# A change to a kernel

A Trainium2 kernel in Tile. Each change is traced through the code before it is run; then its result is given, and at the end why.

## The inputs

From the reference program:

~~~python
D_MODEL = 1024
BATCH = 1
SEQ = 512
DEPTH = 1
DEC_BATCH = 8
DEC_SEQ = 4
PAST_LEN = 4096
PAGE_SIZE = 128
SSD_INNER = D_MODEL
SSD_HEAD_DIM = 64
SSD_HEADS = SSD_INNER // SSD_HEAD_DIM
SSD_GROUPS = 2
SSD_STATE = 64
SSD_CONV = 4
SSD_CONV_CH = SSD_INNER + 2 * SSD_GROUPS * SSD_STATE
MLSTM_INNER = D_MODEL
MLSTM_HEADS = 4
MLSTM_HEAD_DIM = MLSTM_INNER // MLSTM_HEADS
CHUNK = 128
D_FF = ((8 * D_MODEL // 3 + 255) // 256) * 256
FFN_CONV = 3
IN_SPLITS = (SSD_INNER, SSD_CONV_CH, SSD_HEADS, MLSTM_INNER, MLSTM_INNER, MLSTM_INNER,
             2 * MLSTM_HEADS, MLSTM_INNER, 2 * D_MODEL)
N_IN = SSD_INNER + SSD_CONV_CH + SSD_HEADS + 4 * MLSTM_INNER + 2 * MLSTM_HEADS + 2 * D_MODEL
ALPHA = (2 * DEPTH) ** 0.25
BETA = (8 * DEPTH) ** -0.25
EPS = 1e-5
kernel_name = "hybrid_ssd_mlstm_convffn_step"
_first_inputs = setup_inputs
_narrow_inputs = setup_inputs
~~~

The reference program's inputs, by name, type and shape:

~~~text
x_prompt: float32 [1, 512, 1024]
x_sample: float32 [8, 4, 1024]
state_ssd: float32 [1, 8, 16, 64, 64]
state_ssd_conv: float32 [1, 8, 3, 1280]
state_mlstm_c: float32 [1, 8, 4, 256, 256]
state_mlstm_n: float32 [1, 8, 4, 256]
state_mlstm_m: float32 [1, 8, 4]
state_ffn_conv: float32 [1, 8, 2, 5632]
w_in: float32 [1, 1024, 8472]
ssd_conv_w: float32 [1, 4, 1280]
ssd_conv_b: float32 [1, 1280]
ssd_dt_bias: float32 [1, 16]
ssd_a_log: float32 [1, 16]
ssd_d: float32 [1, 16]
ssd_norm_w: float32 [1, 1024]
mlstm_gate_b: float32 [1, 8]
mlstm_norm_w: float32 [1, 1024]
w_branch_a: float32 [1, 1024, 1024]
w_branch_b: float32 [1, 1024, 1024]
w_out: float32 [1, 1024, 1024]
ln1_g: float32 [1, 1024]
ln1_b: float32 [1, 1024]
ffn_w_up: float32 [1, 1024, 5632]
ffn_conv_w: float32 [1, 3, 5632]
ffn_conv_b: float32 [1, 5632]
ffn_w_down: float32 [1, 2816, 1024]
ln2_g: float32 [1, 1024]
ln2_b: float32 [1, 1024]
~~~

## The kernel

This version passes the check below. Parts that the changes do not touch are left out, as marked.

~~~python
from contextlib import ExitStack, contextmanager
import concourse.bass as bass
import concourse.tile as tile
from concourse import mybir
from concourse._compat import with_exitstack
F32 = mybir.dt.float32
F32R = mybir.dt.float32r
BF16 = mybir.dt.bfloat16
AF = mybir.ActivationFunctionType
ALU = mybir.AluOpType
PSUM = bass.MemoryType.PSUM
T = 544
TP = 512
HF = ((0, 272), (272, 544))
NB = 8
DFF = 2816
NF = DFF // 128
ALPHA = 2.0 ** 0.25
EPS = 1e-5
BIG = 2.0 ** 100
_P = {}
_n = 0
for _name, _w in (
    ("rb", 1), ("cw", 40), ("cb", 10), ("dd", 8), ("nw", 8), ("mw", 8),
    ("g1", 8), ("b1", 8), ("g2", 8), ("b2", 8), ("fw", 132), ("fb", 44),
    ("arow", 1), ("m0", 8),
):
    _P[_name] = (_n, _n + _w)
    _n += _w
NPRM = _n
_C = {}
_n = 0
for _name, _w in (
    ("ident", 128), ("tri", 128), ("tri32", 32), ("mean", 128), ("ones", 128), ("bm", 8),
    ("bmq", 256), ("sgn", 1), ("sela", 16), ("selm", 4), ("selg", 128), ("m8", 8), ("g2", 2),
    ("rg", 64),
):
    _C[_name] = (_n, _n + _w)
    _n += _w
NCON = _n
@with_exitstack
def hybrid_step(ctx: ExitStack, tc: tile.TileContext, h):
    nc = tc.nc
    V, S, G, PE = nc.vector, nc.scalar, nc.gpsimd, nc.tensor
    con = ctx.enter_context(tc.tile_pool(name="con", bufs=1))
    wp = ctx.enter_context(tc.tile_pool(name="wp", bufs=2))
    kt = ctx.enter_context(tc.tile_pool(name="kt", bufs=1))
    pmm = ctx.enter_context(tc.tile_pool(name="pmm", bufs=4, space=PSUM))
    pms = ctx.enter_context(tc.tile_pool(name="pms", bufs=4, space=PSUM))
    def xt(name, dt=F32R):
        return kt.tile([128, T], dt, tag="x", name=name, bufs=16)
    def yt(shape, name, dt=F32):
        return kt.tile(shape, dt, tag="y", name=name, bufs=32)
    def qt(shape, name, dt=F32):
        return kt.tile(shape, dt, tag="q", name=name, bufs=12)
    def mm_ps(name="mm"):
        return pmm.tile([128, 512], F32, tag="mm", name=name)
    def ps(name="ps"):
        return pms.tile([128, 512], F32, tag="ps", name=name)
    def split(hi, lo, src, scale=None):
        if scale is None:
            S.copy(hi, src)
            V.tensor_sub(lo, src, hi.bitcast(F32))
        else:
            S.activation(hi, src, AF.Copy, scale=scale)
            V.scalar_tensor_tensor(lo, src, scale, hi.bitcast(F32), ALU.mult, ALU.subtract)
    def w_tiles():
        raw = wp.tile([128, 1024], F32, tag="raw", name="wraw", bufs=3)
        wh = wp.tile([128, 1024], F32R, tag="wh", name="wh", bufs=2)
        wl = wp.tile([128, 1024], F32R, tag="wl", name="wl", bufs=2)
        return raw, wh, wl
    side = []
    def aside(pieces, rate=1):
        side.append((pieces, rate))
    def load_w(src, n=1024, share=False):
        with tc.high_priority(offset=1000000):
            out = load_w_(src, n, share)
        for _ in range(side[0][1] if side else 0):
            if next(side[0][0], None) is None:
                side.pop(0)
                break
        return out
    def flush():
        while side:
            for _ in side.pop(0)[0]:
                pass
    @contextmanager
    def behind_weights():
        with tc.issue_after(last_split[0].ins), tc.issue_after(last_split[1].ins):
            yield
    last_split = [None, None]
    def load_w_(src, n, share):
        raw, wh, wl = w_tiles()
        nc.sync.dma_start(out=raw[:, :n], in_=src)
        last_split[0] = S.copy(wh[:, :n], raw[:, :n])
        m = 768 if share else n
        last_split[1] = V.tensor_sub(wl[:, :m], raw[:, :m], wh[:, :m].bitcast(F32))
        if m < n:
            G.tensor_sub(wl[:, m:n], raw[:, m:n], wh[:, m:n].bitcast(F32))
        return wh, wl
    def gemm_k(psl, w0, w1, x, first, last, halves=(0, 1)):
        xh, xl = x
        for p, hf in zip(psl, halves):
            a, b = HF[hf]
            PE.matmul(p[:, :272], w0, xh[:, a:b], start=first, stop=False)
            PE.matmul(p[:, :272], w0, xl[:, a:b], start=False, stop=False)
        for p, hf in zip(psl, halves):
            a, b = HF[hf]
            PE.matmul(p[:, :272], w1, xh[:, a:b], start=False, stop=last)
    def gemm(srcs, X, halves=(0, 1), share=False, bank=None):
        if not isinstance(srcs, list):
            srcs = [(srcs, 8)]
        psl = [(bank or mm_ps)() for _ in halves]
        kk = 0
        for src, nk in srcs:
            wh, wl = load_w(src, nk * 128, share)
            for k in range(nk):
                c = slice(k * 128, k * 128 + 128)
                gemm_k(psl, wh[:, c], wl[:, c], X[kk], kk == 0, kk == len(X) - 1, halves)
                kk += 1
        return psl
    epsc = con.tile([128, 4], F32, name="epsc")
# ... lines 123 to 131 left out
    X = []
    psf = [[mm_ps(), mm_ps()] for _ in range(2)] + [[ps(), ps()] for _ in range(2)]
    prm = con.tile([128, NPRM], F32, name="prm")
    cst = con.tile([128, NCON], F32, name="cst")
# ... lines 136 to 161 left out
    def P(name, i=None, n=1):
        a, b = _P[name]
        return prm[:, a:b] if i is None else prm[:, a + i : a + i + n]
    def C(name):
        a, b = _C[name]
        return cst[:, a:b]
    ident = C("ident")
    sela = con.tile([64, 16], F32R, name="sela")
    V.tensor_copy(sela, C("sela")[0:64])
    selw = con.tile([64, 4], F32R, name="selw")
    V.tensor_copy(selw, C("selm")[0:64])
    selm = con.tile([64, 4], F32R, name="selm")
    V.tensor_scalar(selm, C("selm")[0:64], -1.0, None, ALU.mult)
    identb = con.tile([128, 128], BF16, name="identb")
    V.tensor_copy(identb, ident)
    mneg32 = con.tile([128, 16, 32], BF16, name="mneg32")
    V.memset(mneg32, 0.0)
    V.tensor_scalar(
        mneg32[0:32], C("tri32")[0:32].unsqueeze(1).to_broadcast([32, 16, 32]), BIG, -BIG,
        ALU.mult, ALU.add,
    )
    w1 = h["w1"]
    OFF = dict(z=0, xs=8, q=15, k=23, v=31, o=39, ga=47, gb=55)
    mixp = ExitStack()
    big = mixp.enter_context(tc.tile_pool(name="big", bufs=1))
    work = mixp.enter_context(tc.tile_pool(name="work", bufs=1))
    def w2(shape, name, dt=F32):
        return work.tile(shape, dt, tag="w2", name=name, bufs=5)
    def w4(shape, name, dt=F32):
        return work.tile(shape, dt, tag="w4", name=name, bufs=3)
    def vmt(shape, name, dt=F32):
        return work.tile(shape, dt, tag="vm", name=name, bufs=1)
    def tiny(shape, name, dt=F32):
        return work.tile(shape, dt, tag="tiny", name=name, bufs=6)
    tm = big.tile([128, 5, 128], F32, name="tm")
    mHL = big.tile([64, T], F32R, name="mHL")
    wHL = big.tile([64, T], F32R, name="wHL")
    wcb = big.tile([128, 4, 12], F32, name="wcb")
    wse = big.tile([32, 4], F32, name="wse")
    dend = big.tile([32, 16], F32, name="dend")
    mo = big.tile([36, 9], F32, name="mo")
    smp = big.tile([128, 24, 32], F32, name="smp")
    def hl(dst, src, a):
        n = a.stop - a.start
        G.memset(dst.bitcast(F32), 0.0)
        S.copy(dst[0:n], src[a])
        (V if a.start else G).tensor_sub(dst[32 : 32 + n], src[a], dst[0:n].bitcast(F32))
    R = slice(32, 36)
    def row(n, name):
        return qt([n, T], name)
    rmask = row(36, "rmask")
# ... lines 213 to 222 left out
    S.activation(ea, ea, AF.Exp, scale=-1.0)
# ... lines 224 to 231 left out
    rt = row(128, "rt")
    G.memset(rt, 0.0)
    V.tensor_copy(rt[0:16], sp[0:16])
    arow = tiny([16, 1], "arow")
    S.activation(arow, P("arow")[0:16], AF.Exp)
    dtar = ea
    V.tensor_scalar(dtar[0:16], sp[0:16], arow, -1.0, ALU.mult, ALU.mult)
    acs = row(16, "acs")
    V.tensor_tensor_scan(acs, rmask[0:16], dtar[0:16], 0.0, ALU.mult, ALU.add)
    ecs = row(16, "ecs")
    S.activation(ecs, acs, AF.Exp)
    V.tensor_scalar(rt[64:80], acs, -1.0, None, ALU.mult)
    aHL = qt([64, T], "aHL", F32R)
    hl(aHL, acs, slice(0, 16))
    eHL = qt([64, T], "eHL", F32R)
    hl(eHL, ecs, slice(0, 16))
    lf, bcu, gr = ea, w_, u
    V.tensor_scalar(lf[R], sp[R], -1.0, None, ALU.mult)
    V.tensor_tensor_scan(bcu[R], rmask[R], lf[R], 0.0, ALU.mult, ALU.add)
    V.tensor_copy(gr[R], u[64:68])
    V.tensor_sub(gr[R], gr[R], bcu[R])
    V.tensor_copy(rt[R], gr[R])
    V.tensor_copy(z0[R, 128:512:128], bcu[R, 127:511:128])
    V.memset(z0[R, 512:544:4], -BIG)
# ... lines 256 to 302 left out
    bt = yt([128, T], "bt")
    ct = yt([128, T], "ct")
    xs = [yt([128, T], "xs") for _ in range(8)]
# ... lines 306 to 340 left out
    pw = ps("pw")
# ... lines 342 to 344 left out
    for c in range(4):
        PE.transpose(pt[:, c * 128 : c * 128 + 128], rt[:, c * 128 : c * 128 + 128], ident)
    V.tensor_copy(tm[:, 0:4], pt.rearrange("p (c r) -> p c r", c=4))
    pt = ps("ptm")
    PE.transpose(pt[0:32, 0:128], rt[:, 512:544], ident)
    PE.transpose(pt[0:32, 128:256], ws, ident)
    V.tensor_copy(tm[0:32, 4], pt[0:32, 0:128])
    V.tensor_copy(wse, pt[0:32, 128 + 32 : 128 + 36])
    V.tensor_copy(dend, pt[0:32, 128 : 128 + 16])
    nc.gpsimd.dma_start(out=h["o_sconv"], in_=cvo)
    gps = (slice(0, 64), slice(64, 128))
    SM = slice(512, 544)
    selp = [yt([64, 4, 128], "selp", F32R) for _ in range(2)]
    for q in range(2):
        sr = yt([64, 4, 128], "selr")
        nc.scalar.dma_start(out=sr, in_=h["selp"][:, 4 * q : 4 * q + 4])
        V.tensor_copy(selp[q], sr)
    btok = yt([128, 4, 128], "btok")
    pb = ps("pb")
    for c in range(4):
        PE.transpose(pb[:, c * 128 : c * 128 + 128], bt[:, c * 128 : c * 128 + 128], ident)
    S.copy(btok, pb.rearrange("p (c n) -> p c n", c=4))
    cbm = []
    for g in range(2):
        pb = ps("pb")
        for c in range(4):
            tk = slice(c * 128, c * 128 + 128)
            PE.matmul(pb[:, tk], bt[gps[g], tk], ct[gps[g], tk], start=True, stop=True)
        cb_ = yt([128, 4, 128], "cbm")
        V.tensor_mul(
            cb_, pb.rearrange("p (c n) -> p c n", c=4), C("tri").unsqueeze(1).to_broadcast([128, 4, 128])
        )
        cbm.append(cb_)
    def ssd_pair(j):
        px = ps("px")
        for c in range(4):
            PE.transpose(px[:, c * 128 : c * 128 + 128], xs[j][:, c * 128 : c * 128 + 128], ident)
        xdt = w2([128, 4, 2, 64], "xdt")
        V.tensor_mul(
            xdt, px.rearrange("p (c i e) -> p c i e", c=4, i=2),
            tm[:, 0:4, j:16:8].unsqueeze(3).to_broadcast([128, 4, 2, 64]),
        )
        ld = []
        xdw = w2([128, 4, 2, 64], "xdw")
        for i in range(2):
            hd = 8 * i + j
            pl = ps("pl")
            p3 = pl.rearrange("p (c t) -> p c t", c=4)
            PE.matmul(
                pl, sela[0:48, hd : hd + 1].to_broadcast([48, 128]), aHL[0:48, 0:512],
                start=True, stop=True,
            )
            l_ = yt([128, 4, 128], "ld")
            for c in range(4):
                V.tensor_scalar(l_[:, c], p3[:, c], tm[:, c, 64 + hd : 65 + hd], 0.0, ALU.add, ALU.min)
            S.activation(l_, l_, AF.Exp)
            G.tensor_mul(xdw[:, :, i], xdt[:, :, i], l_[:, :, 127:128].to_broadcast([128, 4, 64]))
            V.tensor_mul(l_, l_, cbm[i])
            ld.append(l_)
        pe_ = ps("pe")
        PE.matmul(pe_, selp[j // 4][0:48, j % 4], eHL[0:48, 0:512], start=True, stop=True)
        ch = yt([128, 512], "ch")
        V.tensor_mul(ch[:, 128:512], pe_[:, 128:512], ct[:, 128:512])
        cd = tiny([128, 4], "cd")
        V.tensor_copy(cd, pe_[:, 127:512:128])
        pst = ps("pst")
        for c in range(4):
            for i in range(2):
                PE.matmul(
                    pst[gps[i], c * 64 : c * 64 + 64], btok[:, c, gps[i]], xdw[:, c, i],
                    start=True, stop=True,
                )
        hv = w2([128, 4, 64], "hv")
        V.tensor_copy(hv[:, 0], pst[:, 0:64])
        for c in range(1, 4):
            V.scalar_tensor_tensor(
                hv[:, c], hv[:, c - 1], cd[:, c : c + 1], pst[:, c * 64 : c * 64 + 64], ALU.mult, ALU.add
            )
        nc.gpsimd.dma_start(out=h["o_hp"][:, j], in_=hv[:, 3])
        py = ps("py")
        for c in range(4):
            tk = slice(c * 128, c * 128 + 128)
            for i in range(2):
                PE.matmul(py[gps[i], tk], xdt[:, c, i], ld[i][:, c], start=True, stop=c == 0)
            if c:
                for i in range(2):
                    PE.matmul(py[gps[i], tk], hv[gps[i], c - 1], ch[gps[i], tk], start=False, stop=True)
        V.scalar_tensor_tensor(xs[j][:, 0:512], xs[j][:, 0:512], P("dd", j), py, ALU.mult, ALU.add)
    for j in range(8):
        ssd_pair(j)
    def ssd_samples():
        h0 = []
        for b in range(8):
            t_ = yt([128, 8, 64], "h0")
            nc.sync.dma_start(out=t_, in_=h["h0"][b])
            h0.append(t_)
        btk = tiny([32, 128], "btk")
        pb0, pb1 = ps("pb0"), ps("pb1")
        PE.transpose(pb0[0:32, 0:128], bt[:, SM], ident)
# ... lines 444 to 446 left out
        cb_ = tiny([32, 2, 32], "cbs")
        for g in range(2):
            V.tensor_mul(cb_[:, g], (pb0, pb1)[g][0:32, 128:160], C("tri32")[0:32])
        xdt = w4([32, 8, 2, 64], "xdts")
        for q in range(2):
            px = ps("px")
            for j in range(4):
                PE.transpose(px[0:32, j * 128 : j * 128 + 128], xs[4 * q + j][:, SM], ident)
            for i in range(2):
                V.tensor_mul(
                    xdt[:, 4 * q : 4 * q + 4, i],
                    px[0:32].rearrange("p (j i e) -> p j i e", j=4, i=2)[:, :, i],
                    tm[0:32, 4, 8 * i + 4 * q : 8 * i + 4 * q + 4].unsqueeze(2).to_broadcast([32, 4, 64]),
                )
        acm = yt([64, 16, 32], "acm", F32R)
        V.tensor_mul(
            acm, aHL[:, SM].bitcast(F32).unsqueeze(1).to_broadcast([64, 16, 32]),
            sela.bitcast(F32).unsqueeze(2).to_broadcast([64, 16, 32]),
        )
        sd = yt([64, 16, 32], "sd", F32R)
        V.tensor_scalar(
            sd, sela.bitcast(F32).unsqueeze(2).to_broadcast([64, 16, 32]), -1.0, None, ALU.mult
        )
        on = yt([64, 128], "on", F32R)
        V.tensor_copy(on, C("ones")[0:64])
        am = yt([64, 128], "am", F32R)
        G.memset(am.bitcast(F32), 0.0)
        V.tensor_copy(am[:, 0:32], aHL[:, SM].bitcast(F32))
        pl = ps("pl")
        p3 = pl.rearrange("p (h t) -> p h t", h=16)
        PE.matmul(p3, on[0:48], acm[0:48], start=True, stop=False)
        PE.matmul(p3, am[0:48], sd[0:48], start=False, stop=False)
        PE.matmul(p3, identb, mneg32, start=False, stop=True)
        ld = yt([32, 16, 32], "lds")
        S.activation(ld, p3[0:32], AF.Exp)
        for g in range(2):
            V.tensor_mul(
                ld[:, 8 * g : 8 * g + 8], ld[:, 8 * g : 8 * g + 8],
                cb_[:, g].unsqueeze(1).to_broadcast([32, 8, 32]),
            )
        xw = w4([128, 2, 8, 64], "xw", F32R)
# ... lines 488 to 536 left out
        pe_ = ps("pe")
# ... lines 538 to 541 left out
        cd = tiny([128, 72], "cds")
        V.tensor_copy(cd, pe_[:, 0:72])
        cde = cd[:, 8:72].rearrange("p (k b) -> p k b", k=8)
        po = ps("po")
        for b in range(8):
# ... lines 547 to 551 left out
            pst = ps("pst")
# ... lines 553 to 559 left out
            nc.gpsimd.dma_start(out=h["o_hs"][b], in_=h0[b])
        yo = yt([128, 8, 64], "yo")
        V.tensor_mul(
            yo, po.rearrange("p (k e) -> p k e", k=8), cd[:, 0:8].unsqueeze(2).to_broadcast([128, 8, 64])
        )
        py = ps("py")
        rg = C("rg").rearrange("p (g t) -> p g t", g=2)
        for j in range(8):
            for i in range(2):
                o = py[gps[i], j * 32 : j * 32 + 32]
                PE.matmul(o, xdt[:, j, i], ld[:, 8 * i + j], start=True, stop=False)
                PE.matmul(o, yo[:, j], rg[:, i], start=False, stop=True)
        for j in range(8):
            V.scalar_tensor_tensor(
                xs[j][:, SM], xs[j][:, SM], P("dd", j), py[:, j * 32 : j * 32 + 32], ALU.mult, ALU.add
            )
    ssd_samples()
    def qkv_head(hd):
        out = []
        for s in range(3):
            for d in range(2):
                j = 2 * hd + d
                psl = gemm(w1[OFF["qkv"[s]] + j], X)
                t_ = qt([128, T], "qkv"[s])
                for p, (a, b) in zip(psl, HF):
                    S.copy(t_[:, a:b], p[:, :272])
                G.tensor_copy(smp[:, 8 * s + j], t_[:, SM])
                out.append(t_)
        return out[0:2], out[2:4], out[4:6]
    heads = [qkv_head(hd) for hd in range(2)]
    sq = yt([128, T], "sqsum")
    Y = []
# ... lines 592 to 605 left out
        split(yh, yl, xs[j], scale=P("nw", j))
        Y.append((yh, yl))
    rsa = big.tile([128, T], F32, name="rsa")
# ... lines 609 to 612 left out
    S.activation(rsa, rsa, AF.Exp, scale=-0.5)
    hmt = []
    def o_gate(js):
        for j in js:
            psl = gemm(w1[OFF["o"] + j], X)
            t_ = yt([128, T], "hmt")
            for p, (a, b) in zip(psl, HF):
                S.activation(t_[:, a:b], p[:, :272], AF.Tanh, scale=0.5)
            V.tensor_scalar(t_, t_, 1.0, P("mw", j), ALU.add, ALU.mult)
            hmt.append(t_)
    def normalise(num, n, tmc, ss, m):
# ... lines 624 to 631 left out
        V.tensor_mul(xx[:n], xx[:n], ss[:n])
        V.tensor_scalar(xx[:n], xx[:n], 1.0 / 256.0, EPS, ALU.mult, ALU.add)
        G.tensor_tensor(xx[:n], xx[:n], epsc[:n, 1:2].to_broadcast([n, m]), ALU.pow)
        V.tensor_mul(rr[:n], rr[:n], xx[:n])
        return rr
    def mlstm_head(hd, q, k, v):
        pwm = ps("pwm")
        p3 = pwm.rearrange("p (c t) -> p c t", c=4)
        PE.matmul(
            pwm, selm[0:36, hd : hd + 1].to_broadcast([36, 128]), mHL[0:36, 0:512], start=True, stop=True
        )
        wt = w2([128, 4, 128], "wt")
        for c in range(4):
            V.tensor_scalar(wt[:, c], p3[:, c], tm[:, c, 32 + hd : 33 + hd], 0.0, ALU.add, ALU.min)
        S.activation(wt, wt, AF.Exp)
        G.tensor_mul(wt, wt, C("tri").unsqueeze(1).to_broadcast([128, 4, 128]))
        pss = ps("pss")
        for c in range(4):
            tk = slice(c * 128, c * 128 + 128)
            for d in range(2):
                PE.matmul(pss[:, tk], k[d][:, tk], q[d][:, tk], start=d == 0, stop=d == 1)
# ... lines 653 to 669 left out
        for z in range(2):
# ... lines 671 to 680 left out
            for c in range(2):
                split(
                    th[:, c], tl[:, c], pk[:, c * 256 : c * 256 + 256], wk[:, 2 * z + c : 2 * z + c + 1]
                )
                kh.append(th[:, c])
                kl.append(tl[:, c])
            if z == 0:
                yield 1
        pw = ps("pw")
        PE.matmul(
            pw, selw[0:36, hd : hd + 1].to_broadcast([36, 128]), wHL[0:36, 0:512], start=True, stop=True
        )
        qp = [None]
        for c in range(1, 4):
            tk = slice(c * 128, c * 128 + 128)
            t_ = yt([128, 2, 2, 128], "qp", F32R)
            for d in range(2):
                V.tensor_mul(q[d][:, tk], q[d][:, tk], pw[:, tk])
                split(t_[:, d, 0], t_[:, d, 1], q[d][:, tk])
            qp.append(t_)
        yield 1
        num = w4([128, 4, 257], "num")
        ss = tiny([128, 4], "ss")
        cm = cp = None
        def product(p, terms):
            for i, ((ah, al), (bh, bl)) in enumerate(terms):
                last = i == len(terms) - 1
                PE.matmul(p, ah, bh, start=i == 0, stop=False)
                PE.matmul(p, ah, bl, start=False, stop=False)
                PE.matmul(p, al, bh, start=False, stop=last)
# ... lines 711 to 748 left out
    def mlstm_samples():
        tmc = tm[0:32, 4]
        pwm = ps("pwm")
        p3 = pwm[:, 0:128].rearrange("p (h t) -> p h t", h=4)
        PE.matmul(p3, identb, mneg32[:, 0:4], start=True, stop=False)
        for hd in range(4):
            PE.matmul(
                p3[:, hd], selm[0:36, hd : hd + 1].to_broadcast([36, 128]), mHL[0:36, SM],
                start=False, stop=hd == 3,
            )
        wt = tiny([32, 4, 32], "wts")
        for hd in range(4):
            S.activation(wt[:, hd], p3[0:32, hd], AF.Exp, bias=tmc[:, 32 + hd : 33 + hd])
        pss = ps("pss")
        for hd in range(4):
# ... lines 764 to 793 left out
        vst = w4([128, 4, 258], "vst", F32R)
        S.copy(vst[0:32], v1)
        S.copy(vst[32:64], v1)
        V.tensor_sub(vst[64:96], v1, vst[0:32].bitcast(F32))
        V.tensor_sub(vst[96:128], v1, vst[0:32].bitcast(F32))
        yield 1
        pw = ps("pw")
        for hd in range(4):
            PE.matmul(
                pw[:, hd * 32 : hd * 32 + 32], selw[0:36, hd : hd + 1].to_broadcast([36, 128]),
                wHL[0:36, SM], start=True, stop=True,
            )
        qs = w2([128, 4, 2, 32], "qs")
        V.tensor_mul(
            qs, smp[:, 0:8].rearrange("p (h d) t -> p h d t", h=4),
            pw[:, 0:128].rearrange("p (h t) -> p h t", h=4).unsqueeze(2).to_broadcast([128, 4, 2, 32]),
        )
        qp = [w2([128, 4, 2, 32], "qp", F32R) for _ in range(2)]
        split(qp[0], qp[1], qs)
        nums = [w2([32, 2, 257], "nums") for _ in range(2)]
        ss = tiny([128, 4], "ss")
        bmq = C("bmq").rearrange("p (b t) -> p b t", b=8)
        for hd in range(4):
# ... lines 817 to 865 left out
        for hd in range(4):
# ... lines 867 to 874 left out
    def branch_a(j):
        pg = gemm(w1[OFF["ga"] + j], X)
        t_ = yt([128, T], "av")
        for p, (a, b) in zip(pg, HF):
            S.activation(t_[:, a:b], p[:, :272], AF.Tanh, scale=0.5)
        V.scalar_tensor_tensor(t_, t_, 1.0, rsa, ALU.add, ALU.mult)
        pa = gemm(h["wa"][j], Y)
        for p, (a, b) in zip(pa, HF):
            V.tensor_mul(t_[:, a:b], t_[:, a:b], p[:, :272])
        av.append(t_)
# ... lines 885 to 887 left out
    for hd in (1, 2):
# ... lines 889 to 897 left out
    def gate_b(j):
        pg = gemm(w1[OFF["gb"] + j], X)
        t_ = qt([128, T], "gb")
        for p, (a, b) in zip(pg, HF):
            ins = S.activation(t_[:, a:b], p[:, :272], AF.Tanh, scale=0.5)
        gb.append(t_)
        return ins
# ... lines 905 to 908 left out
    H = []
# ... lines 910 to 913 left out
    M = []
# ... lines 915 to 922 left out
        pb = gemm(h["wb"][j], H)
# ... lines 924 to 931 left out
    fp = ffn.enter_context(tc.tile_pool(name="fp", bufs=1))
    def ft(shape, name):
        return fp.tile(shape, F32, tag="fw", name=name, bufs=12)
    def lt(name, bufs):
        return fp.tile([128, 272], F32, tag=name, name=name, bufs=bufs)
    table = "natural_log_exp_and_others"
    class Norm:
        def __init__(self, r, hf, emit, sums, n):
            self.n = n
            self.r, self.hf, self.emit = r, hf, emit
            self.split = emit is emit1
            self.sum, self.sq = (t[:, slice(*HF[hf])] for t in sums)
        def before(self, k):
            if k >= self.n:
                V.scalar_tensor_tensor(self.r[k], self.r[k], ALPHA, self.neg, ALU.mult, ALU.add)
        def tile(self, k, p):
            if k < self.n:
                V.scalar_tensor_tensor(self.r[k], self.r[k], ALPHA, p, ALU.mult, ALU.add)
                if k == 0:
                    G.tensor_copy(self.sum, self.r[0])
                else:
                    G.tensor_add(self.sum, self.sum, self.r[k])
                if k == self.n - 1:
                    self.centre()
            else:
                V.tensor_add(self.r[k], self.r[k], p)
                self.late(k)
        def centre(self):
            c = ps("pcen")[:, :272]
            PE.matmul(c, C("ones"), self.sum, start=True, stop=True)
            self.neg = self.sum
            V.tensor_scalar(self.neg, c, -1.0 / (128 * self.n), None, ALU.mult)
            for k in range(self.n):
                V.tensor_add(self.r[k], self.r[k], self.neg)
                s = self.sq if k == 0 else lt("lsq", 2)
                S.activation(s, self.r[k], AF.Square)
                if k:
                    G.tensor_add(self.sq, self.sq, s)
        def late(self, k):
            s = lt("lsq", 2)
            S.activation(s, self.r[k], AF.Square)
            if k == self.n:
                self.dl, self.va = ps("pdel")[:, :272], ps("pvar")[:, :272]
            PE.matmul(self.dl, C("mean"), self.r[k], start=k == self.n, stop=k == 7)
            if k < 7:
                G.tensor_add(self.sq, self.sq, s)
            else:
                PE.matmul(self.va, C("mean"), self.sq, start=True, stop=False)
                PE.matmul(self.va, C("mean"), s, start=False, stop=True)
# ... lines 981 to 999 left out
        def finish_aside(self, n):
            def pieces():
                it = self.finish(n)
                while True:
                    with behind_weights():
                        if next(it, None) is None:
                            return
                    yield 1
            aside(pieces())
        def finish_now(self):
            for _ in self.finish(8):
                pass
    JW, JD = 1, 7
    X1 = [(xt("x1h"), xt("x1l")) for _ in range(8)]
    def emit1(k, hf, x, rs):
        b = P("b1", k)
        V.scalar_tensor_tensor(x, x, P("g1", k), rs, ALU.mult, ALU.mult)
        hi, lo = (t[:, slice(*HF[hf])] for t in X1[k])
        S.activation(hi, x, AF.Identity, bias=b)
        V.scalar_tensor_tensor(lo, x, b, hi.bitcast(F32), ALU.add, ALU.subtract)
    def in_order(product, ln, n):
        for j in range(n):
            product(ln, j)
        for j in range(n, 8):
            product(ln[:1], j)
        ln[0].finish_aside(2 if n < 3 else 4)
        for j in range(n, 8):
            product(ln[1:], j)
        flush()
    def wo(lns, j):
        for ln in lns:
            ln.before(j)
        psl = gemm(h["wo"][j], M, [ln.hf for ln in lns], len(lns) == 1)
        for ln, p in zip(lns, psl):
            ln.tile(j, p[:, :272])
    with tc.issue_after(last_tanh.ins):
        S.preload_act_table_set(table)
    sums = [yt([128, T], "lsum") for _ in range(2)]
    ln = [Norm([t[:, slice(*HF[hf])] for t in xres], hf, emit1, sums, 6) for hf in range(2)]
    in_order(wo, ln, JW)
    fh = fp.tile([128, 44, 8, 2], F32, name="fh")
    nc.gpsimd.dma_start(out=fh, in_=h["fconv"])
    fo = fp.tile([128, 44, 18], F32, name="fo")
    def up_raw(j):
        raw = ft([128, 562], "fraw")
        G.memset(raw[:, 0:2], 0.0)
        G.tensor_copy(raw[:, 514:562].rearrange("p (b i) -> p b i", b=8)[:, :, 0:2], fh[:, j])
        return raw
    def up_a(raw, p):
        S.copy(raw[:, 2:274], p[:, :272])
# ... lines 1050 to 1064 left out
    HS = []
    def up_out(gate, val):
        ins = S.activation(gate[:, 0:560], gate[:, 0:560], AF.Silu)
        hp = ft([128, T], "hp")
        V.tensor_mul(hp[:, 0:512], gate[:, 0:512], val[:, 0:512])
        sv = [x[:, 514:562].rearrange("p (b i) -> p b i", b=8)[:, :, 0:4] for x in (gate, val)]
        V.tensor_mul(hp[:, 512:544].rearrange("p (b i) -> p b i", b=8), sv[0], sv[1])
        new = qt if len(HS) < 6 else yt
        hi, lo = new([128, T], "fh_", F32R), new([128, T], "fl_", F32R)
        split(hi, lo, hp)
        HS.append((hi, lo))
        return ins
    NA = 3
# ... lines 1078 to 1097 left out
    def emit2(k, hf, x, rs):
        g, b = P("g2", k), P("b2", k)
        if k < 6:
            V.scalar_tensor_tensor(x, x, g, rs, ALU.mult, ALU.mult)
            S.activation(x, x, AF.Identity, bias=b)
        else:
            G.tensor_mul(x, x, rs)
            V.tensor_scalar(x, x, g, b, ALU.mult, ALU.add)
        if k % 2:
            nc.sync.dma_start(out=h["o_y"][hf, k // 2], in_=r2[hf][k // 2])
    def down(lns, j):
        srcs = [(h["wd"][j, :, 0:1024], 8), (h["wd"][j, :, 1024:2048], 8), (h["wd"][j, :, 2048:2816], 6)]
        for ln in lns:
            x = [t[:, slice(*HF[ln.hf])].bitcast(F32) for t in X1[j]]
            G.tensor_add(ln.r[j], x[0], x[1])
            ln.before(j)
        psl = gemm(srcs, HS, [ln.hf for ln in lns], len(lns) == 1)
        for ln, p in zip(lns, psl):
            ln.tile(j, p[:, :272])
    with tc.issue_after(last_silu.ins):
        S.preload_act_table_set(table)
    sums = [ft([128, T], "lsum") for _ in range(2)]
# ... lines 1120 to 1123 left out
def _constants():
    import numpy as np
    c = np.zeros((128, NCON), np.float32)
    def put(name, a):
        lo, hi = _C[name]
        a = np.asarray(a, np.float32)
        assert a.shape[1] == hi - lo, name
        c[: a.shape[0], lo:hi] = a
    i = np.arange(128)
    e = np.arange(16)
    s = np.arange(32)
    put("ident", np.eye(128))
    put("tri", i[:, None] <= i[None, :])
    put("tri32", (s[:, None] // 4 == s[None, :] // 4) & (s[:, None] <= s[None, :]))
    put("mean", np.full((128, 128), 1.0 / 1024.0))
    put("ones", np.ones((128, 128)))
    put("bm", (i[:, None] % 32) // 4 == np.arange(8)[None, :])
    put("bmq", np.broadcast_to((np.arange(8)[:, None] == s[None, :] // 4).reshape(1, 256), (128, 256)))
    put("sela", i[:64, None] % 32 == e[None, :])
    put("selm", i[:64, None] % 32 == np.arange(4)[None, :])
    put("selg", e[:, None] // 8 == i[None, :] // 64)
    put("m8", e[:, None] % 8 == np.arange(8)[None, :])
    put("g2", e[:, None] // 8 == np.arange(2)[None, :])
    put("rg", i[:, None] % 64 == np.arange(64)[None, :])
    sg = np.ones((68, 1))
    sg[32:36] = -1.0
    put("sgn", sg)
    return c
_OUTS = {
# ... lines 1153 to 1155 left out
def kernel(**inputs):
# ... lines 1157 to 1162 left out
    def blocks(w):
        K, N = w.shape
        return np.ascontiguousarray(
            w.reshape(K // 128, 128, N // 128, 128).transpose(2, 1, 0, 3).reshape(N // 128, 128, K)
        )
    def chan(v):
        return v.reshape(-1, 128).T
# ... lines 1170 to 1190 left out
    prm = np.zeros((128, NPRM), f32)
    def put(name, val):
        lo, hi = _P[name]
        prm[: val.shape[0], lo:hi] = val
# ... lines 1195 to 1207 left out
    put("b2", chan(a["ln2_b"][0]))
    put("fw", a["ffn_conv_w"][0].reshape(3, 44, 128).transpose(2, 1, 0).reshape(128, 132))
    put("fb", chan(a["ffn_conv_b"][0]))
    put("arow", a["ssd_a_log"][0][:, None])
    m0 = np.zeros((36, 8), f32)
    m0[32:36] = a["state_mlstm_m"][0].T
    put("m0", m0)
    d["prm"] = prm
    d["cst"] = _constants()
    rmask = np.ones((36, 544), f32)
    rmask[:, 0:512:128] = 0.0
    rmask[:, 512::4] = 0.0
    d["rmask"] = rmask
    d["sconv"] = np.ascontiguousarray(a["state_ssd_conv"][0][..., perm_c].reshape(8, 3, 10, 128).transpose(3, 2, 0, 1))
    d["fconv"] = np.ascontiguousarray(a["state_ffn_conv"][0].reshape(8, 2, 44, 128).transpose(3, 2, 0, 1))
    d["h0"] = np.ascontiguousarray(
        a["state_ssd"][0].reshape(8, 2, 8, 64, 64).transpose(0, 1, 4, 2, 3).reshape(8, 128, 8, 64)
    )
    cn = np.zeros((8, 4, 256, 258), f32)
    cn[..., :256] = a["state_mlstm_c"][0]
    cn[..., 256] = a["state_mlstm_n"][0]
    d["c0"] = np.ascontiguousarray(cn.reshape(8, 4, 2, 128, 258).transpose(1, 0, 3, 2, 4))
    e = np.arange(64)[:, None, None]
    m = np.arange(128)[None, None, :]
    d["selp"] = (e % 32 == 8 * (m // 64) + np.arange(8)[None, :, None]).astype(f32)
    nc = _bacc.Bacc("TRN2", target_bir_lowering=False, num_devices=1)
    arrays, hd = {}, {}
    for name, arr in d.items():
        arrays[f"in_{name}"] = arr
        hd[name] = nc.dram_tensor(f"in_{name}", arr.shape, F32, kind="ExternalInput").ap()
    for name, shape in _OUTS.items():
        hd[name] = nc.dram_tensor(f"out_{name}", shape, F32, kind="ExternalOutput").ap()
    with _tile.TileContext(nc, schedule_with_timeline_sim=True) as tc:
        hybrid_step(tc, hd)
    r = _run(nc, [arrays], core_ids=[0]).results[0]
# ... lines 1243 to 1261 left out
    return tuple(np.ascontiguousarray(t) for t in outs)
~~~

## The check

Each version is built for the chip and then run in the instruction-level simulator with its race detector on. The run must end, and the outputs must be finite and agree with the reference within bounds. A version can fail by a data race, a semaphore race, a deadlock, NaN or inf, wrong values, a read of memory that it has not written, or a refusal by the build. The simulator fills memory that was never written with NaN and refuses most reads of bytes that still belong to an earlier tile. Tile gives a tile its slot at its first write; tiles of one tag take their slots in the order in which the code first writes them, while other ready work may be reordered; a deadlock over slots is found when the kernel is built. The race detector takes semaphore waits and drains, with what follows from them, as order. Queue order serves between TensorE's matmuls and transposes, except in the row-tile case below; on another engine it does not order a compute instruction's write after an earlier compute instruction's read, whatever the distance. It also counts as data races, when nothing orders them, two engines on one PSUM bank and 32-partition quadrant, reads included; two matmuls from different row tiles of one tiling mode into one bank and quadrant; and two Pool instructions in which different Q7 cores both read or both write the same 16 partitions, the cores being counted from each operand's start partition. A wait on an engine's compute instruction covers its earlier compute instructions. Most reads of SBUF or PSUM bytes last written under another tensor's name are refused, padding included.

## Change 1, to the kernel above

~~~diff
--- before.py
+++ after.py
@@ -32,8 +32,8 @@
 _n = 0
 for _name, _w in (
     ("ident", 128), ("tri", 128), ("tri32", 32), ("mean", 128), ("ones", 128), ("bm", 8),
-    ("bmq", 256), ("sgn", 1), ("sela", 16), ("selm", 4), ("selg", 128), ("m8", 8), ("g2", 2),
-    ("rg", 64),
+    ("bmq", 256), ("sgn", 1), ("sela", 16), ("selb", 48), ("selm", 4), ("selg", 128), ("m8", 8),
+    ("g2", 2), ("rg", 64), ("triq", 64),
 ):
     _C[_name] = (_n, _n + _w)
     _n += _w
@@ -166,12 +166,12 @@
         a, b = _C[name]
         return cst[:, a:b]
     ident = C("ident")
-    sela = con.tile([64, 16], F32R, name="sela")
-    V.tensor_copy(sela, C("sela")[0:64])
-    selw = con.tile([64, 4], F32R, name="selw")
-    V.tensor_copy(selw, C("selm")[0:64])
-    selm = con.tile([64, 4], F32R, name="selm")
-    V.tensor_scalar(selm, C("selm")[0:64], -1.0, None, ALU.mult)
+    sela = con.tile([128, 16], F32R, name="sela")
+    V.tensor_copy(sela, C("sela"))
+    selw = con.tile([128, 4], F32R, name="selw")
+    V.tensor_copy(selw, C("selm"))
+    selm = con.tile([128, 4], F32R, name="selm")
+    V.tensor_scalar(selm, C("selm"), -1.0, None, ALU.mult)
     identb = con.tile([128, 128], BF16, name="identb")
     V.tensor_copy(identb, ident)
     mneg32 = con.tile([128, 16, 32], BF16, name="mneg32")
@@ -194,8 +194,8 @@
     def tiny(shape, name, dt=F32):
         return work.tile(shape, dt, tag="tiny", name=name, bufs=6)
     tm = big.tile([128, 5, 128], F32, name="tm")
-    mHL = big.tile([64, T], F32R, name="mHL")
-    wHL = big.tile([64, T], F32R, name="wHL")
+    mHL = big.tile([128, T], F32R, name="mHL")
+    wHL = big.tile([128, T], F32R, name="wHL")
     wcb = big.tile([128, 4, 12], F32, name="wcb")
     wse = big.tile([32, 4], F32, name="wse")
     dend = big.tile([32, 16], F32, name="dend")
@@ -240,10 +240,22 @@
     V.tensor_tensor_scan(acs, rmask[0:16], dtar[0:16], 0.0, ALU.mult, ALU.add)
     ecs = row(16, "ecs")
     S.activation(ecs, acs, AF.Exp)
-    V.tensor_scalar(rt[64:80], acs, -1.0, None, ALU.mult)
-    aHL = qt([64, T], "aHL", F32R)
-    hl(aHL, acs, slice(0, 16))
-    eHL = qt([64, T], "eHL", F32R)
+    V.tensor_copy(rt[64:80], acs)
+    aHL = qt([128, 288], "aHL", F32R)
+    G.memset(aHL.bitcast(F32), 0.0)
+    ah = qt([16, T], "ah", F32R)
+    S.copy(ah, acs)
+    for r in range(2):
+        o = aHL[:, 0:256].rearrange("p (c t) -> p c t", c=4)
+        hi, fu = (
+            x[:, 0:512].rearrange("p (c r t) -> p c r t", c=4, r=2)[:, :, r] for x in (ah.bitcast(F32), acs)
+        )
+        G.tensor_copy(o[64 * r : 64 * r + 16], hi)
+        G.tensor_sub(o[64 * r + 32 : 64 * r + 48], fu, hi)
+    G.tensor_copy(aHL[0:16, 256:288], ah[:, 512:544].bitcast(F32))
+    G.tensor_sub(aHL[32:48, 256:288], acs[:, 512:544], ah[:, 512:544].bitcast(F32))
+    aS = aHL[:, 256:288]
+    eHL = qt([128, T], "eHL", F32R)
     hl(eHL, ecs, slice(0, 16))
     lf, bcu, gr = ea, w_, u
     V.tensor_scalar(lf[R], sp[R], -1.0, None, ALU.mult)
@@ -354,27 +366,24 @@
     nc.gpsimd.dma_start(out=h["o_sconv"], in_=cvo)
     gps = (slice(0, 64), slice(64, 128))
     SM = slice(512, 544)
-    selp = [yt([64, 4, 128], "selp", F32R) for _ in range(2)]
-    for q in range(2):
-        sr = yt([64, 4, 128], "selr")
-        nc.scalar.dma_start(out=sr, in_=h["selp"][:, 4 * q : 4 * q + 4])
-        V.tensor_copy(selp[q], sr)
     btok = yt([128, 4, 128], "btok")
     pb = ps("pb")
     for c in range(4):
         PE.transpose(pb[:, c * 128 : c * 128 + 128], bt[:, c * 128 : c * 128 + 128], ident)
     S.copy(btok, pb.rearrange("p (c n) -> p c n", c=4))
-    cbm = []
+    cbm = yt([128, 2, 4, 64], "cbm")
     for g in range(2):
         pb = ps("pb")
         for c in range(4):
-            tk = slice(c * 128, c * 128 + 128)
-            PE.matmul(pb[:, tk], bt[gps[g], tk], ct[gps[g], tk], start=True, stop=True)
-        cb_ = yt([128, 4, 128], "cbm")
+            for r in range(2):
+                tk = slice(c * 128 + r * 64, c * 128 + r * 64 + 64)
+                PE.matmul(
+                    pb[gps[r], c * 64 : c * 64 + 64], bt[gps[g], tk], ct[gps[g], tk], start=True, stop=True
+                )
         V.tensor_mul(
-            cb_, pb.rearrange("p (c n) -> p c n", c=4), C("tri").unsqueeze(1).to_broadcast([128, 4, 128])
-        )
-        cbm.append(cb_)
+            cbm[:, g], pb[:, 0:256].rearrange("p (c n) -> p c n", c=4),
+            C("triq").unsqueeze(1).to_broadcast([128, 4, 64]),
+        )
     def ssd_pair(j):
         px = ps("px")
         for c in range(4):
@@ -384,52 +393,70 @@
             xdt, px.rearrange("p (c i e) -> p c i e", c=4, i=2),
             tm[:, 0:4, j:16:8].unsqueeze(3).to_broadcast([128, 4, 2, 64]),
         )
-        ld = []
+        sel = yt([128, 3, 2, 64], "sel", F32R)
+        S.copy(
+            sel, C("selb")[:, 6 * j : 6 * j + 6].rearrange("p (z m) -> p z m", z=3).unsqueeze(3).to_broadcast(
+                [128, 3, 2, 64])
+        )
+        sel = sel.rearrange("p z m e -> p z (m e)")
+        pl = ps("pl")
+        p4 = pl.rearrange("p (i c t) -> p i c t", i=2, c=4)
+        for i in range(2):
+            PE.matmul(
+                pl[:, 256 * i : 256 * i + 256], sel[:, i], aHL[:, 0:256], start=True, stop=True
+            )
+        ld = yt([128, 2, 4, 64], "ld")
+        for i in range(2):
+            asum = tm[:, 0:4, 64 + 8 * i + j : 65 + 8 * i + j].to_broadcast([128, 4, 64])
+            V.tensor_tensor(ld[:, i], p4[:, i], asum, ALU.min)
+            V.tensor_sub(ld[:, i], ld[:, i], asum)
+        S.activation(ld, ld, AF.Exp)
         xdw = w2([128, 4, 2, 64], "xdw")
         for i in range(2):
-            hd = 8 * i + j
-            pl = ps("pl")
-            p3 = pl.rearrange("p (c t) -> p c t", c=4)
-            PE.matmul(
-                pl, sela[0:48, hd : hd + 1].to_broadcast([48, 128]), aHL[0:48, 0:512],
-                start=True, stop=True,
+            G.tensor_mul(xdw[:, :, i], xdt[:, :, i], ld[:, i, :, 63:64].to_broadcast([128, 4, 64]))
+        V.tensor_mul(ld, ld, cbm)
+        pe_ = ps("pe")
+        PE.matmul(pe_, sel[:, 2], eHL[:, 0:512], start=True, stop=True)
+        ch = yt([128, 512], "ch")
+        V.tensor_mul(ch[:, 64:512], pe_[:, 64:512], ct[:, 64:512])
+        cd = tiny([128, 8], "cd")
+        V.tensor_copy(cd, pe_[:, 63:512:64])
+        pst = [ps("pst") for _ in range(2)]
+        for c in range(4):
+            for r in range(2):
+                for i in range(2):
+                    PE.matmul(
+                        pst[r][gps[i], c * 64 : c * 64 + 64], btok[gps[r], c, gps[i]], xdw[gps[r], c, i],
+                        start=True, stop=True,
+                    )
+        hv = w2([128, 8, 64], "hv")
+        V.tensor_copy(hv[:, 0], pst[0][:, 0:64])
+        for k in range(1, 8):
+            o = (k // 2) * 64
+            V.scalar_tensor_tensor(
+                hv[:, k], hv[:, k - 1], cd[:, k : k + 1], pst[k % 2][:, o : o + 64], ALU.mult, ALU.add
             )
-            l_ = yt([128, 4, 128], "ld")
-            for c in range(4):
-                V.tensor_scalar(l_[:, c], p3[:, c], tm[:, c, 64 + hd : 65 + hd], 0.0, ALU.add, ALU.min)
-            S.activation(l_, l_, AF.Exp)
-            G.tensor_mul(xdw[:, :, i], xdt[:, :, i], l_[:, :, 127:128].to_broadcast([128, 4, 64]))
-            V.tensor_mul(l_, l_, cbm[i])
-            ld.append(l_)
-        pe_ = ps("pe")
-        PE.matmul(pe_, selp[j // 4][0:48, j % 4], eHL[0:48, 0:512], start=True, stop=True)
-        ch = yt([128, 512], "ch")
-        V.tensor_mul(ch[:, 128:512], pe_[:, 128:512], ct[:, 128:512])
-        cd = tiny([128, 4], "cd")
-        V.tensor_copy(cd, pe_[:, 127:512:128])
-        pst = ps("pst")
+        nc.gpsimd.dma_start(out=h["o_hp"][:, j], in_=hv[:, 7])
+        py = [ps("py") for _ in range(2)]
         for c in range(4):
+            for r in range(2):
+                for i in range(2):
+                    PE.matmul(
+                        py[r][gps[i], c * 64 : c * 64 + 64], xdt[gps[r], c, i], ld[gps[r], i, c],
+                        start=True, stop=True,
+                    )
+        po = ps("po")
+        for k in range(1, 8):
+            tk = slice(k * 64, k * 64 + 64)
             for i in range(2):
-                PE.matmul(
-                    pst[gps[i], c * 64 : c * 64 + 64], btok[:, c, gps[i]], xdw[:, c, i],
-                    start=True, stop=True,
-                )
-        hv = w2([128, 4, 64], "hv")
-        V.tensor_copy(hv[:, 0], pst[:, 0:64])
-        for c in range(1, 4):
+                PE.matmul(po[gps[i], tk], hv[gps[i], k - 1], ch[gps[i], tk], start=True, stop=True)
+        x4 = xs[j][:, 0:512].rearrange("p (c r t) -> p c r t", c=4, r=2)
+        for r in range(2):
             V.scalar_tensor_tensor(
-                hv[:, c], hv[:, c - 1], cd[:, c : c + 1], pst[:, c * 64 : c * 64 + 64], ALU.mult, ALU.add
+                x4[:, :, r], x4[:, :, r], P("dd", j), py[r][:, 0:256].rearrange("p (c t) -> p c t", c=4),
+                ALU.mult, ALU.add,
             )
-        nc.gpsimd.dma_start(out=h["o_hp"][:, j], in_=hv[:, 3])
-        py = ps("py")
-        for c in range(4):
-            tk = slice(c * 128, c * 128 + 128)
-            for i in range(2):
-                PE.matmul(py[gps[i], tk], xdt[:, c, i], ld[i][:, c], start=True, stop=c == 0)
-            if c:
-                for i in range(2):
-                    PE.matmul(py[gps[i], tk], hv[gps[i], c - 1], ch[gps[i], tk], start=False, stop=True)
-        V.scalar_tensor_tensor(xs[j][:, 0:512], xs[j][:, 0:512], P("dd", j), py, ALU.mult, ALU.add)
+        V.tensor_add(xs[j][:, 64:512], xs[j][:, 64:512], po[:, 64:512])
     for j in range(8):
         ssd_pair(j)
     def ssd_samples():
@@ -458,24 +485,24 @@
                     px[0:32].rearrange("p (j i e) -> p j i e", j=4, i=2)[:, :, i],
                     tm[0:32, 4, 8 * i + 4 * q : 8 * i + 4 * q + 4].unsqueeze(2).to_broadcast([32, 4, 64]),
                 )
-        acm = yt([64, 16, 32], "acm", F32R)
+        acm = yt([128, 16, 32], "acm", F32R)
         V.tensor_mul(
-            acm, aHL[:, SM].bitcast(F32).unsqueeze(1).to_broadcast([64, 16, 32]),
-            sela.bitcast(F32).unsqueeze(2).to_broadcast([64, 16, 32]),
-        )
-        sd = yt([64, 16, 32], "sd", F32R)
+            acm, aS.bitcast(F32).unsqueeze(1).to_broadcast([128, 16, 32]),
+            sela.bitcast(F32).unsqueeze(2).to_broadcast([128, 16, 32]),
+        )
+        sd = yt([128, 16, 32], "sd", F32R)
         V.tensor_scalar(
-            sd, sela.bitcast(F32).unsqueeze(2).to_broadcast([64, 16, 32]), -1.0, None, ALU.mult
-        )
-        on = yt([64, 128], "on", F32R)
-        V.tensor_copy(on, C("ones")[0:64])
-        am = yt([64, 128], "am", F32R)
+            sd, sela.bitcast(F32).unsqueeze(2).to_broadcast([128, 16, 32]), -1.0, None, ALU.mult
+        )
+        on = yt([128, 128], "on", F32R)
+        V.tensor_copy(on, C("ones"))
+        am = yt([128, 128], "am", F32R)
         G.memset(am.bitcast(F32), 0.0)
-        V.tensor_copy(am[:, 0:32], aHL[:, SM].bitcast(F32))
+        V.tensor_copy(am[:, 0:32], aS.bitcast(F32))
         pl = ps("pl")
         p3 = pl.rearrange("p (h t) -> p h t", h=16)
-        PE.matmul(p3, on[0:48], acm[0:48], start=True, stop=False)
-        PE.matmul(p3, am[0:48], sd[0:48], start=False, stop=False)
+        PE.matmul(p3, on, acm, start=True, stop=False)
+        PE.matmul(p3, am, sd, start=False, stop=False)
         PE.matmul(p3, identb, mneg32, start=False, stop=True)
         ld = yt([32, 16, 32], "lds")
         S.activation(ld, p3[0:32], AF.Exp)
@@ -567,8 +594,11 @@
         for j in range(8):
             for i in range(2):
                 o = py[gps[i], j * 32 : j * 32 + 32]
-                PE.matmul(o, xdt[:, j, i], ld[:, 8 * i + j], start=True, stop=False)
-                PE.matmul(o, yo[:, j], rg[:, i], start=False, stop=True)
+                PE.matmul(o, xdt[:, j, i], ld[:, 8 * i + j], start=j == 0, stop=False)
+        for j in range(8):
+            for i in range(2):
+                o = py[gps[i], j * 32 : j * 32 + 32]
+                PE.matmul(o, yo[:, j], rg[:, i], start=False, stop=j == 7)
         for j in range(8):
             V.scalar_tensor_tensor(
                 xs[j][:, SM], xs[j][:, SM], P("dd", j), py[:, j * 32 : j * 32 + 32], ALU.mult, ALU.add
@@ -638,7 +668,7 @@
         pwm = ps("pwm")
         p3 = pwm.rearrange("p (c t) -> p c t", c=4)
         PE.matmul(
-            pwm, selm[0:36, hd : hd + 1].to_broadcast([36, 128]), mHL[0:36, 0:512], start=True, stop=True
+            pwm, selm[:, hd : hd + 1].to_broadcast([128, 128]), mHL[:, 0:512], start=True, stop=True
         )
         wt = w2([128, 4, 128], "wt")
         for c in range(4):
@@ -688,7 +718,7 @@
                 yield 1
         pw = ps("pw")
         PE.matmul(
-            pw, selw[0:36, hd : hd + 1].to_broadcast([36, 128]), wHL[0:36, 0:512], start=True, stop=True
+            pw, selw[:, hd : hd + 1].to_broadcast([128, 128]), wHL[:, 0:512], start=True, stop=True
         )
         qp = [None]
         for c in range(1, 4):
@@ -753,7 +783,7 @@
         PE.matmul(p3, identb, mneg32[:, 0:4], start=True, stop=False)
         for hd in range(4):
             PE.matmul(
-                p3[:, hd], selm[0:36, hd : hd + 1].to_broadcast([36, 128]), mHL[0:36, SM],
+                p3[:, hd], selm[:, hd : hd + 1].to_broadcast([128, 128]), mHL[:, SM],
                 start=False, stop=hd == 3,
             )
         wt = tiny([32, 4, 32], "wts")
@@ -800,8 +830,8 @@
         pw = ps("pw")
         for hd in range(4):
             PE.matmul(
-                pw[:, hd * 32 : hd * 32 + 32], selw[0:36, hd : hd + 1].to_broadcast([36, 128]),
-                wHL[0:36, SM], start=True, stop=True,
+                pw[:, hd * 32 : hd * 32 + 32], selw[:, hd : hd + 1].to_broadcast([128, 128]),
+                wHL[:, SM], start=True, stop=True,
             )
         qs = w2([128, 4, 2, 32], "qs")
         V.tensor_mul(
@@ -1140,6 +1170,12 @@
     put("bm", (i[:, None] % 32) // 4 == np.arange(8)[None, :])
     put("bmq", np.broadcast_to((np.arange(8)[:, None] == s[None, :] // 4).reshape(1, 256), (128, 256)))
     put("sela", i[:64, None] % 32 == e[None, :])
+    r3, j3, m3 = i[:, None, None], np.arange(8)[None, :, None], np.arange(2)[None, None, :]
+    put("selb", np.stack([
+        (r3 % 32 == j3) & (r3 // 64 == m3), (r3 % 32 == 8 + j3) & (r3 // 64 == m3),
+        (r3 < 64) & (r3 % 32 == 8 * m3 + j3),
+    ], 2).reshape(128, 48))
+    put("triq", i[:, None] % 64 <= np.arange(64)[None, :])
     put("selm", i[:64, None] % 32 == np.arange(4)[None, :])
     put("selg", e[:, None] // 8 == i[None, :] // 64)
     put("m8", e[:, None] % 8 == np.arange(8)[None, :])
@@ -1215,7 +1251,8 @@
     d["prm"] = prm
     d["cst"] = _constants()
     rmask = np.ones((36, 544), f32)
-    rmask[:, 0:512:128] = 0.0
+    rmask[0:16, 0:512:64] = 0.0
+    rmask[16:36, 0:512:128] = 0.0
     rmask[:, 512::4] = 0.0
     d["rmask"] = rmask
     d["sconv"] = np.ascontiguousarray(a["state_ssd_conv"][0][..., perm_c].reshape(8, 3, 10, 128).transpose(3, 2, 0, 1))
@@ -1227,9 +1264,6 @@
     cn[..., :256] = a["state_mlstm_c"][0]
     cn[..., 256] = a["state_mlstm_n"][0]
     d["c0"] = np.ascontiguousarray(cn.reshape(8, 4, 2, 128, 258).transpose(1, 0, 3, 2, 4))
-    e = np.arange(64)[:, None, None]
-    m = np.arange(128)[None, None, :]
-    d["selp"] = (e % 32 == 8 * (m // 64) + np.arange(8)[None, :, None]).astype(f32)
     nc = _bacc.Bacc("TRN2", target_bir_lowering=False, num_devices=1)
     arrays, hd = {}, {}
     for name, arr in d.items():
~~~

### Trace

1. The diff, hunk by hunk.
- `_C`: adds `selb` (48 columns) and `triq` (64 columns).
- `sela`, `selw`, `selm`: 128 partitions.
- `mHL`, `wHL`: 128 partitions.
- `rt[64:80]` now holds `acs` with its sign kept. `aHL` becomes `[128, 288]`, a new q tile `ah` appears, and `eHL` gets 128 partitions.
- `selp` is removed; `cbm` becomes one y tile of 64-wide half-chunks.
- `ssd_pair`: 64-token chunks, new tiles `sel`, `ld`, `hv[128,8,64]`, and banks `pst` x2, `py` x2, `po`.
- `ssd_samples`: operands of 128 partitions, `aS`, and the `py` start flags.
- mLSTM: four selector matmuls over 128 rows.
- Host: `selb`, `triq`, `rmask`, and removal of `d["selp"]`.

2. Constants. For `selb`, each stacked array is `[128, 8, 2]`; stacking on axis 2 gives `[128, 8, 3, 2]`, or 48 columns, so the width assert holds. Slice `6*j : 6*j+6` is then (z, m). For j=0, z=1, m=1 the ones are at rows 72 and 104. `triq` is `[128, 64]`. `_constants` starts from zeros, and `sela`/`selm` put only 64 rows, so rows 64..127 are zeros. The DMA that loads `cst` is among left-out lines, but the tile and array both follow `NCON`.

3. Are all rows of the widened tiles written? `hl` does `G.memset(dst.bitcast(F32), 0.0)` over all of `dst`, so `eHL` has zeros in 64..127. The `mHL`/`wHL` writers are left out; if they use `hl`, the same line covers them. No printed line shows another writer. `selw` rows 64..127 are zero, so finite rows there add nothing.

4. `aHL`. View `o` is `[128, 4, 64]`. With r=0, columns c*128+0..63 go to rows 0..15 (high) and 32..47 (low). With r=1, columns c*128+64..127 go to rows 64..79 and 96..111. Start partitions are 0, 32, 64 and 96. Rows 16..31 and the other gaps keep the memset's zeros. Columns 256:288 receive the samples in rows 0..15 and 32..47, the rest zero. Every byte is written under this name.

5. Is the order among these Pool writes sound? `G.memset(aHL.bitcast(F32), 0.0)` writes rows 64..79 with core 4, and `G.tensor_copy(o[64 * r : 64 * r + 16], hi)` at r=1 starts at 64, so the check counts core 0. Rows 32..47 and 96..111 have the same pattern. In old `hl`, `S.copy(dst[0:n], src[a])` stood between the memset and the Pool subtract, and carried a wait. Now `S.copy(ah, acs)` touches another tile and does not depend on the memset. The order can come from the write-after-write edge itself. The access history sees the same bytes of one tile, and Tile records WAW edges and emits all semaphores. Whether it emits a wait when both ends are Pool is not visible in printed code. The Trainium skill's "GPSIMD Engine Reference" says consecutive Pool instructions are no barrier between cores, so without that wait this is a race. This stays the main open risk. The Pool reads all start at partition 0 (`ah`, `acs`), so no two reads differ in core.

6. q slots. `ah` adds one tile between `aHL` and `eHL`. Its readers come before `eHL`'s first write, so `eHL` can wait for `ah` without a cycle. `ah` itself needs a slot while `acs` and `ecs` live. Printed names are rmask, ea, w_, u, sp, z0, rt, acs, ecs, aHL, making `ah` about the eleventh of 12. The full list is left out.

7. The scan. `rmask[0:16, 0:512:64]` resets `acs` at each half; rows 32..35 retain 128. `pl[64m+e, 256i+64c+t]` sums rows 64m+8i+j and 64m+32+8i+j, giving `acs` of head 8i+j at token 128c+64m+t. `tm[s, c, 64+8i+j]` is `acs` at source s. `min(p, asum) - asum` equals min(acs_t - acs_s, 0), as wanted. One input is PSUM, which is legal for VectorE. Partition s in half m meets only targets in that half.

8. `cbm`. `pb[gps[r], c*64...]` is B of half r against C of half r for group g. Within one `pb` every matmul has row tile g; the other g takes another tile. All 256 read columns are written on all four quadrants. There is no accumulation, so repeated `start=True` clears bits that nobody needs.

9. State. `ld[:, i, :, 63:64]` is the decay to the half's end. `pst[r]` takes `btok[gps[r]...]`, row tile r, in its own bank. For k=0, `hv[:,0]` is `pst[0][:,0:64]`; for k=3 the operand is `pst[1]` at 64; for k=7 it is `pst[1]` at 192. `cd` column k is `pe_` at column 63+64k, the decay over half k. `sel[:,2]` has rows 8m+j and 32+8m+j below 64, matching `eHL`. The final state is `hv[:, 7]`.

10. Output. `py[r]` uses row tile r only. `po` mixes row tiles 0 and 1 in one bank: i=0 writes quadrants 0 and 1, i=1 writes quadrants 2 and 3, so bank and quadrant never coincide. k=1..7 writes columns 64..511, exactly those read by `V.tensor_add(xs[j][:, 64:512]...)`. `x4[:, :, r]` and `py[r]` both are `[128, 4, 64]`, covering every token.

11. Do the extra PSUM tiles deadlock? First writes run px, pl, pe, pst0, pst1, py0, py1, po over 4 slots. `pst1` waits for `px`, released by the `xdt` multiply. `py0` can take `pl`, `py1` can take `pe`, and `po` takes `pst0` after the `hv` chain, which needs no later tile. No cycle. In y, sel, ld and ch make three per pair, as ld, ld, ch did; w2 still has three, with `hv` 2048 bytes against `nums` at 2056.

12. Samples. `start=j == 0` at i=0 clears the bank over quadrants 0 and 1, and at i=1 over 2 and 3. The Trainium skill's "PSUM — Partial Sum Buffer" says the clear spans the whole 2 KiB bank on the written quadrants, so j=1..7 find clear bits and overwrite. The second loop accumulates on set bits. All K=32 products use row tile 0, and the later ones are K=128. For `p3`, `acm` and `sd` are zero in rows 64..127 through `sela`. `am` comes from `aS`, which is finite.

13. Sign of `rt[64:80]`. Printed readers of `tm` columns 64..79 are only in `ssd_pair`, now adapted. Left-out sample lines could read them; nothing printed does.

14. Space. `cst` grows by 112*4 = 448 bytes per partition. The other changes raise no slot's bytes, and `aHL`/`ah` fit existing q slots. The total cannot be formed with `vm` and other tiles unseen.

15. Weighing. The arithmetic, banks and bits close. The riskiest access is the Pool write to `aHL` rows 32.. and 64.. after the Pool memset, closed by Tile's tracked WAW edge on the same tile. If nothing gives a wait there, a data race comes first. Slots and space are lesser risks. A pass is forecast with that reserve.

Verdict before the run: it passes the check (chance of passing: 64 in 100).

### Result

The version passed the check. It also gave the right result on a Trainium2 chip.

## Why change 1 passed

A near version failed with a data race:

~~~text
PsumBankConflict: PSUM bank conflict (core 0): PE WRITE(py_1163) and the earlier PE WRITE(py_1163) both use PSUM bank 4, partitions 0-31, and nothing orders them: the earlier instruction is PE instruction #793 and engine PE is only synchronized with PE instructions through #775. PSUM collision: two Tensor Engine matmuls from different row tiles (stationary operands at SBUF partitions 64 and 0, tiling mode 64x64) write the same PSUM bank quadrant (partitions 0-63 and 0-63) without ordering. The PE array runs different row tiles of one tiling mode concurrently; on trn2 this is NRT error 1004 (PSUM_COLLISION) at 4 or more fp32 columns per matmul and silently wrong sums at 1-2 columns.
[cut]
~~~

From that version to this one:

~~~diff
--- before.py
+++ after.py
@@ -241,5 +241,5 @@
     ecs = row(16, "ecs")
     S.activation(ecs, acs, AF.Exp)
-    V.tensor_scalar(rt[64:80], acs, -1.0, None, ALU.mult)
+    V.tensor_copy(rt[64:80], acs)
     aHL = qt([128, 288], "aHL", F32R)
     G.memset(aHL.bitcast(F32), 0.0)
@@ -444,13 +444,11 @@
                     PE.matmul(
                         py[r][gps[i], c * 64 : c * 64 + 64], xdt[gps[r], c, i], ld[gps[r], i, c],
-                        start=c == 0, stop=False,
+                        start=True, stop=True,
                     )
+        po = ps("po")
         for k in range(1, 8):
-            o = (k // 2) * 64
+            tk = slice(k * 64, k * 64 + 64)
             for i in range(2):
-                PE.matmul(
-                    py[k % 2][gps[i], o : o + 64], hv[gps[i], k - 1], ch[gps[i], k * 64 : k * 64 + 64],
-                    start=False, stop=k > 5,
-                )
+                PE.matmul(po[gps[i], tk], hv[gps[i], k - 1], ch[gps[i], tk], start=True, stop=True)
         x4 = xs[j][:, 0:512].rearrange("p (c r t) -> p c r t", c=4, r=2)
         for r in range(2):
@@ -459,4 +457,5 @@
                 ALU.mult, ALU.add,
             )
+        V.tensor_add(xs[j][:, 64:512], xs[j][:, 64:512], po[:, 64:512])
     for j in range(8):
         ssd_pair(j)
~~~

The place most easily broken is the 64-token split of the output products in `ssd_pair`. The within-half product `xdt[gps[r], c, i]` has its stationary operand at partition 0 or 64 by `r`; the state product `hv[gps[i], k - 1]` has it at 0 or 64 by `i`.

The near version put the state product into `py[k % 2]`, the banks that already took the within-half product as `py[r]`. With `r` = 1, `i` = 0 and an odd `k`, a matmul from row tile 64 and one from row tile 0 both write partitions 0-63 of one bank. The message names that pair: `py_1163`, bank 4, operands at "64 and 0", "tiling mode 64x64". Its rule, also in the Trainium skill's "PSUM — Partial Sum Buffer", is that different row tiles of one tiling mode may not write one bank and quadrant unordered; queue order does not serve there.

In this version `py[r]` receives row tile `r` only. The state product goes to `po = ps("po")`, where `i` fixes both row tile and quadrants: 0 with partitions 0-63, 1 with 64-127. The sum is rejoined by `V.tensor_add(xs[j][:, 64:512], xs[j][:, 64:512], po[:, 64:512])`, over exactly the columns k = 1..7 write.

The trace in hindsight. Step 10 decided it: `py[r]` holds one row tile, and in `po` the row tiles never share a quadrant. Step 9 gives the same for `pst[r]`, step 8 for each `pb`.



Step 5's doubt, the Pool memset of `aHL` followed by Pool writes counted on other cores, is settled for the checker by the pass; the message says nothing of it. Step 15 ranked that place above the row-tile one, which the near version shows to be the nearer hazard. The pass also settles the slot and space doubts of steps 6, 11 and 14. Steps 2, 3, 6, 13 and 14 leaned partly on left-out lines, and say so.

To carry over. When a change cuts a contraction into 64-row halves, list for each PSUM bank the start partition of every stationary operand, its tiling mode and the quadrants written: two row tiles of one tiling mode must not meet in one quadrant unless something other than TensorE queue order separates them.
